# A change to a kernel

A Trainium2 kernel in raw Bass. Each change is traced through the code before it is run; then its result is given, and at the end why.

## The inputs

From the reference program:

~~~python
D_MODEL = 1024
BATCH = 1
SEQ = 2048
DEPTH = 1
HEAD_DIM = 64
RWKV_HEADS = 8
RWKV_WIDTH = RWKV_HEADS * HEAD_DIM
DECAY_LORA = 32
AAA_LORA = 32
ATTN_HEADS = 8
ATTN_WIDTH = ATTN_HEADS * HEAD_DIM
MIX_WIDTH = RWKV_WIDTH + ATTN_WIDTH
Q_RANK = 256
KV_RANK = 128
IDX_HEADS = 4
IDX_DIM = 64
TOPK_MAX = 256
Q_BLOCK = 128
NORM_EPS = 1e-6
LN_EPS = 1e-5
GN_EPS = 64e-5
SHIFT_SIZES = [RWKV_WIDTH, RWKV_WIDTH, RWKV_WIDTH, DECAY_LORA, AAA_LORA]
SHIFT_COLS = sum(SHIFT_SIZES)
IN_SIZES = [SHIFT_COLS, RWKV_WIDTH, Q_RANK, KV_RANK, IDX_DIM, IDX_HEADS, ATTN_WIDTH]
IN_COLS = sum(IN_SIZES)
SHIFT_SPLITS = np.cumsum(SHIFT_SIZES)[:-1].tolist()
IN_SPLITS = np.cumsum(IN_SIZES)[:-1].tolist()
N_MIXERS = 2
N_MEM = 256
MIX_WIDTH_2 = D_MODEL
MEM_HEADS = 4
MEM_WIDTH = MIX_WIDTH_2 // 4
MEM_HEAD_DIM = MEM_WIDTH // MEM_HEADS
MAIN_WIDTH = MIX_WIDTH_2 - MEM_WIDTH
MLA_HEADS = 12
QK_NOPE = 64
QK_ROPE = 32
V_HEAD = MAIN_WIDTH // MLA_HEADS
Q_LORA = (3 * D_MODEL) // 8
def setup_inputs(seed=0):
    out = dict(first_inputs(seed))
    for name, value in second_inputs(seed + 1).items():
        if name != "x":
            out[name + "_2"] = value
    return out
def setup_inputs(seed=0):
    import zlib
    import numpy as np
    out = dict(_drawn_inputs(seed))
    spreads = {}
    factors = {'k_k': 8.0,
     'gn_g': 2.846,
     'gn_b': 7.29,
     'q_norm_g': 6.982,
     'kv_norm_g': 8.0,
     'kidx_g': 7.654,
     'kidx_b': 8.0,
     'norm_g_l0_2': 8.0,
     'q_norm_g_l0_2': 8.0,
     'kv_norm_g_l0_2': 8.0,
     'mem_norm_g_l0_2': 8.0,
     'final_norm_g_2': 2.791}
    for name, (base, spread) in spreads.items():
        noise = np.random.default_rng([zlib.crc32(name.encode()), seed]).standard_normal(out[name].shape)
        drawn = base * np.exp(spread * noise) if base else spread * noise
        out[name] = __import__('jax').numpy.asarray(drawn.astype(out[name].dtype))
    for name, factor in factors.items():
        out[name] = (out[name] * factor).astype(out[name].dtype)
    return out
~~~

## The kernel

This version passes the check below. Parts that the changes do not touch are left out, as marked.

~~~python
import math
from contextlib import ExitStack
import numpy as np
import concourse.bass as bass
from concourse import mybir
F32 = mybir.dt.float32
FR = mybir.dt.float32r
BF16 = mybir.dt.bfloat16
I32 = mybir.dt.int32
ALU = mybir.AluOpType
ACT = mybir.ActivationFunctionType
AX = mybir.AxisListType.X
T = 2048
D = 1024
NT = T // 128
# ... lines 16 to 19 left out
N_EARLY = 4
# ... lines 21 to 33 left out
class Book:
# ... lines 35 to 39 left out
    def close(self):
        self.open = None
# ... lines 42 to 46 left out
        self.name, self.sem, self.by, self.at, self.book = name, sem, by, {}, book
    def up(self, *key):
        if not self.sem.known:
            assert key not in self.at, (self.name, key)
            self.sem.count += self.by
            self.at[key] = self.sem.count
            self.book.note("up", (id(self), key))
        return self.sem.handle, self.by
# ... lines 55 to 58 left out
    def then_inc(self, sem, by):
        return self
def each(ap):
    return math.prod(ap.shape[1:])
class Desk:
# ... lines 64 to 70 left out
    def wait_ge(self, signal, *key):
        if any(isinstance(k, int) and k < 0 for k in key):
            return
        if self.e is None:
            self.book.note("wait", (id(signal), key))
            return
        value = signal.at[key]
        if self.past.get(signal.sem, 0) < value:
            self.past[signal.sem] = value
            self.e.wait_ge(signal.sem.handle, value)
# ... lines 81 to 91 left out
    def dma(self, out, src):
        return self.e.dma_start(out, src) if self.e else self.idle(0.1, "dma")
    def mm(self, out, a, b, start=True, stop=True):
        if not self.e:
            part = (2 if a.shape[0] <= 64 else 1) * (2 if each(a) <= 64 else 1)
            return self.idle(0.00048 * each(b) / (2 if a.shape[0] <= 64 else 1) if a.dtype == FR else 0.03 + 0.0019 * max(64, each(b)) / part)
        return self.e.matmul(out, a, b, start=start, stop=stop, skip_group_check=True)
    def turn(self, out, src, ident):
        return self.e.transpose(out, src, ident) if self.e else self.idle(0.17)
    def act(self, out, src, f, bias=0.0, scale=1.0, acc=None):
        if not self.e:
            table = {ACT.Sqrt: "root", ACT.Exp: "exp", ACT.Tanh: "exp"}.get(f)
            return self.idle(0.1 + 0.00098 * each(out) + (0.19 if acc is not None else 0.0), table)
        if acc is None:
            return self.e.activation(out, src, f, bias=bias, scale=scale)
        return self.e.activation(out, src, f, bias=bias, scale=scale, accum_out=acc)
    def tt(self, out, a, b, op):
        return self.e.tensor_tensor(out, a, b, op) if self.e else self.vector(out)
    def ts(self, out, a, s1, s2, op0, op1=None):
        if not self.e:
            return self.vector(out)
        if op1 is None:
            return self.e.tensor_scalar(out, a, s1, None, op0)
        return self.e.tensor_scalar(out, a, s1, s2, op0, op1)
    def stt(self, out, a, s, b, op0, op1):
        if not self.e:
            return self.vector(out)
        return self.e.scalar_tensor_tensor(out=out, in0=a, scalar=s, in1=b, op0=op0, op1=op1)
# ... lines 120 to 123 left out
    def recip(self, out, a):
        return self.e.reciprocal(out, a) if self.e else self.vector(out, 0.15, 0.0063)
    def reduce(self, out, a, op, negate=False):
        return self.e.tensor_reduce(out, a, AX, op, negate=negate) if self.e else self.vector(a)
# ... lines 128 to 140 left out
class Order:
# ... lines 142 to 144 left out
    def bank(self, k, n=0):
# ... lines 146 to 154 left out
    def settle(self):
        place = {k: n for n, k in enumerate(self.pieces)}
        made = {x[1] for parts in self.books.values() for _, items in parts for x in items if x[0] == "up"}
        lanes = {}
        for engine, parts in self.books.items():
# ... lines 160 to 165 left out
        free, table, at = {e: 0.0 for e in lanes}, {e: "exp" for e in lanes}, {}
# ... lines 167 to 171 left out
        while any(lanes[e] for e in lanes):
# ... lines 173 to 196 left out
            last = t
            for y in items:
                if y[0] == "claim":
                    some = sorted((empty(n), n) for n in range(len(used)) if empty(n) is not None)[:len(y[1])]
# ... lines 201 to 205 left out
            for y in items:
                if y[0] == "op":
# ... lines 208 to 211 left out
                    last = t + (7.0 if y[2] == "dma" else 0.2)
# ... lines 213 to 218 left out
def spread(ap, n):
    return ap.unsqueeze(2).broadcast_to([ap.shape[0], ap.shape[1], n])
# ... lines 221 to 225 left out
def program(nc, A):
    ctx = ExitStack()
    with ctx:
# ... lines 229 to 246 left out
        big = ctx.enter_context(nc.psum_tensor("psum", [128, 4096], F32))
        bank = [big[:, 512 * i:512 * i + 512] for i in range(8)]
        scratch = {}
        for name, shape in (("q", [768, T]), ("sg", [512, T]), ("gaT", [512, T]), ("bon", [512, T]), ("ckvT", [128, T]), ("kidx", [128, T]),
# ... lines 251 to 253 left out
            scratch[name] = nc.dram_tensor("scr_" + name, shape, F32, kind="Internal").ap()
        for name, rows in (("hT", D), ("c2", 640), ("qn", 768), ("qr", 384), ("kn", 768)):
            for part in ("h", "l"):
                scratch[name + part] = nc.dram_tensor(f"scr_{name}{part}", [rows, T], F32, kind="Internal").ap()
        for name, rows in (("krr", 64), ("qm", 256), ("cos", 128), ("sin", 128)):
            scratch[name] = nc.dram_tensor("scr_" + name, [rows, T], F32, kind="Internal").ap()
        scratch["keys"] = nc.dram_tensor("scr_keys", [16, 128, 2, 512], F32, kind="Internal").ap()
        scratch["bias"] = nc.dram_tensor("scr_bias", [N_EARLY, 128, 1024], BF16, kind="Internal").ap()
        scratch["mrow"] = nc.dram_tensor("scr_mrow", [48, 4, 128], F32, kind="Internal").ap()
        def feat(name):
            return scratch[name].rearrange("(k p) t -> p k t", p=128)
# ... lines 265 to 276 left out
        class Stack:
            def __init__(self):
                self.c = ExitStack()
            def sb(self, name, shape, dt=F32):
                return self.c.enter_context(nc.sbuf_tensor(name, shape, dt))
            def two(self, name, shape, dt=F32, n=2):
                return [self.sb(f"{name}{i}", shape, dt) for i in range(n)]
# ... lines 284 to 297 left out
        SA = Stack()
# ... lines 299 to 304 left out
        under = Stack()
# ... lines 306 to 308 left out
        raw = SA.two("raw", [128, 4, 512])
# ... lines 310 to 356 left out
        def weave(weight, *lists):
            marked = []
            for n, x in enumerate(lists):
                at, all_ = 0.0, sum(weight(k) for k in x)
# ... lines 361 to 557 left out
        early.bank = lambda k, e: bank[4 + e]
# ... lines 559 to 666 left out
        def before(k, n=1):
# ... lines 668 to 767 left out
        def pe_a(q):
            q.wait_ge(d_cst)
            for k in q.pieces(turns_a):
# ... lines 771 to 786 left out
                elif what in ("half", "p"):
# ... lines 788 to 791 left out
                    h, wh, wl = xc[c % 2], wah[s % 4], wal[s % 4]
# ... lines 793 to 854 left out
        def act_a(q):
# ... lines 856 to 859 left out
            for k in q.pieces(turns_a):
# ... lines 861 to 925 left out
                elif what == "sum":
# ... lines 927 to 931 left out
                    q.act(rs[:, :], bank[small[k][0]], ACT.Sqrt, bias=eps[:, n // 2:n // 2 + 1],
                          scale=(1.0 / 256, 1.0 / 128, 1.0 / 64)[n]).then_inc(*a_act.up("sqrt", c, n))
# ... lines 934 to 1214 left out
        sb, two = P2.sb, P2.two
# ... lines 1216 to 1253 left out
        bias = two("bias", [128, T], BF16, n=3)
# ... lines 1255 to 1260 left out
        mx = two("mx", [128, 8], n=4)
# ... lines 1262 to 1376 left out
        late.bank = turns_2.bank
# ... lines 1378 to 1471 left out
        def pe_2(q):
            for k in q.pieces(turns_2):
# ... lines 1474 to 1580 left out
                elif what in ("gn0", "gn1", "gn2"):
                    i = k[1]
                    last = {"gn0": "yc", "gn1": "gv", "gn2": "yn"}[what]
# ... lines 1584 to 1662 left out
        def act_2(q):
            for k in q.pieces(turns_2):
# ... lines 1665 to 1697 left out
                elif what == "exp":
                    b, x = k[1:]
                    N = 128 * (nth(b) + 1)
                    for e in range(2):
                        p = Pb[pbuf(x, e)][:, 0:N]
                        q.wait_ge(t_dve, "max", b, x, e)
                        q.act(p, p, ACT.Exp, bias=mx[pbuf(x, e)][:, 4:5],
                              acc=sums(b)[:, 2 * x + e:2 * x + e + 1]).then_inc(*t_act.up("exp", b, x, e))
# ... lines 1706 to 1917 left out
        class Mix:
            def __init__(self, name, source, weight, resid, gain, top):
# ... lines 1920 to 1922 left out
                if top:
# ... lines 1924 to 1931 left out
                    later = two(f"{name}_r", [128, D])
# ... lines 1933 to 1945 left out
                    self.rest = sb(f"{name}_rest", [128, 512])
                    self.cs = two(f"{name}_cs", [128, 512])
# ... lines 1948 to 1958 stand in the diff
                    self.spare = two(f"{name}_s", [128, 2, 512], FR) + [sb(f"{name}_s2", [128, 2, 512])]
                    self.yh = two(f"{name}_yh", [128, 8, 128], FR)
                    self.yl = two(f"{name}_yl", [128, 8, 128], FR)
                    self.junk = sb(f"{name}_j", [128, D], BF16)
# ... lines 1963 to 1966 left out
                if top:
                    self.raw = [x[:, :] for x in self.o + self.g + self.x[1:3]]
                else:
                    self.raw = [x[:, :] for x in self.o[2:3] + self.g + early + self.o[0:1]]
                S.c.close()
                self.top = top
# ... lines 1973 to 1979 stand in the diff
                    order += [("half", last, 0), ("half", last, 1)]
# ... lines 1981 to 1987 stand in the diff
                        order += [("y", n), ("split", n), ("x", n)]
# ... lines 1989 to 2000 stand in the diff
                        if top:
                            order += [("second", n - 1), ("turn", n - 1, 0), ("turn", n - 1, 1), ("keep", n - 1)]
                    if top and n == 13:
# ... lines 2004 to 2012 stand in the diff
                return slice(128 * n, 128 * n + 128)
            def kept(self, i):
                if i < 4:
                    sl = slice(128 * i, 128 * i + 128)
                    return hc[0][:, 0, :, sl], hc[0][:, 1, :, sl]
                return self.hh[i % 2][:, :, :], self.hl[i % 2][:, :, :]
        def weight_upper(q, M, c):
            q.wait_ge(M.d_w[c], c)
# ... lines 2021 to 2027 stand in the diff
                q.wait_ge(e_dve, "y", 2 * i + 1)
            q.wait_ge(M.pe, "mm", i - 2, 1)
            q.act(M.yh[i % 2][:, :, :], M.y[i % 3][:, :, :], ACT.Copy).then_inc(*M.act.up("yh", i))
        def y_lower(q, M, i):
            q.wait_ge(M.act, "yh", i)
# ... lines 2033 to 2038 stand in the diff
                    c = k[1]
                    if c == 6 and M.top:
# ... lines 2041 to 2055 stand in the diff
                    if i == 10 and M.top:
                        q.dma(raw_w[0][:, :, :], A["w_in2"][0]).then_inc(*d_w4[0].up(0))
                elif k[0] == "x":
                    i = k[1]
                    if M.top and i == 0:
                        continue
                    if M.top and i in (1, 2):
                        q.wait_ge(M.dve, "wl", 5 + i)
# ... lines 2064 to 2079 left out
                elif k[0] == "keep" and k[1] > 3:
# ... lines 2081 to 2084 left out
                    q.dma(feat("hTh")[:, :, sl], M.hh[i % 2].bitcast(F32)[:, :, :]).then_inc(*M.d_hh[i % 2].up(i))
                    q.wait_ge(M.dve, "hl", i, 1)
                    q.wait_ge(M.d_hl[i % 2], max(i - 2, 3) if i > 5 else -1)
                    q.dma(feat("hTl")[:, :, sl], M.hl[i % 2].bitcast(F32)[:, :, :]).then_inc(*M.d_hl[i % 2].up(i))
# ... lines 2089 to 2106 left out
                    q.wait_ge(M.d_cs[e], 3)
            for i in range(NT - 3, NT):
# ... lines 2109 to 2127 stand in the diff
                    i, n = k[1], k[2]
                    b = bank[2 * (i % 2) + n]
                    h, l = M.yh[i % 2], M.yl[i % 2]
                    sl = slice(512 * n, 512 * n + 512)
                    q.wait_ge(M.dve, "yl", i)
# ... lines 2133 to 2140 stand in the diff
                    t.then_inc(*M.pe.up("mm", i, n))
                elif k[0] == "turn":
# ... lines 2143 to 2153 left out
        def mix_act(q, M):
            q.dma(M.gf[:, :], M.gain).then_inc(*M.d_g.up())
            if M.top:
                q.dma(M.g2[:, :], A["g_row2"]).then_inc(*M.d_g2.up())
            if M.top:
                q.dma(M.raw[7], M.weight[7]).then_inc(*M.d_w[7].up(7))
            for k in q.pieces(M.order):
                if k[0] == "w":
# ... lines 2162 to 2167 stand in the diff
                    i = k[1]
                    q.wait_ge(M.dve, "o", i, 1)
                    q.wait_ge(M.act, "sq", i - 1)
                    q.act(M.junk[:, :], M.o[i % 3][:, :], ACT.Square, acc=M.ss[:, i:i + 1]).then_inc(*M.act.up("sq", i))
                elif k[0] == "second":
# ... lines 2173 to 2175 left out
                    q.act(M.hjunk[:, :], M.g[i % 3][:, :], ACT.Square, acc=M.hss[:, i:i + 1]).then_inc(*M.act.up("hsq", i))
                elif k[0] == "turn":
# ... lines 2178 to 2181 left out
                    q.act(M.kept(i)[0][:, 4 * j:4 * j + 4, :], quads(bank[4 + (2 * i + j) % 4]), ACT.Copy).then_inc(*M.act.up("hh", i, j))
                elif k[0] == "first4":
                    q.wait_ge(M.dve, "arg", 3, 1)
                    q.wait_ge(d_w4[0], 0)
                    q.act(w4h[0][:, :, :], raw_w[0][:, :, :], ACT.Copy).then_inc(*b_act.up("wh", 0))
# ... lines 2187 to 2191 left out
        def mix_dve(q, M):
            for k in q.pieces(M.order):
# ... lines 2194 to 2205 stand in the diff
                    i, n = k[1], k[2]
                    sl = slice(512 * n, 512 * n + 512)
# ... lines 2208 to 2246 left out
                elif k[0] == "angle" and k[3] == 1:
# ... lines 2248 to 2266 left out
                    q.stt(M.rest[:, :], M.turns[:, :], -c1, M.ang[:, :], ALU.mult, ALU.add).then_inc(*M.dve.up("rest1", c, f))
                    q.wait_ge(M.dve, "rest1", c, f)
                    q.stt(M.rest[:, :], M.turns[:, :], -c2, M.rest[:, :], ALU.mult, ALU.add).then_inc(*M.dve.up("rest2", c, f))
# ... lines 2270 to 2273 left out
                    q.ts(M.rest[:, :], M.rest[:, :], 3.1415925, -3.1415925, ALU.min, ALU.max).then_inc(*M.dve.up("arg", c, f))
        def mix_pool(q, M):
# ... lines 2276 to 2283 stand in the diff
                    q.ts(M.ss[:, NT + i:NT + i + 1], M.ss[:, i:i + 1], 1.0 / D, 1e-6, ALU.mult, ALU.add).then_inc(*M.pool.up("ms", i))
                    q.wait_ge(M.pool, "ms", i)
                    q.tt(M.ss[:, 2 * NT + i:2 * NT + i + 1], M.ss[:, NT + i:NT + i + 1], neghalf[:, 0:1],
                         ALU.pow).then_inc(*M.pool.up("rs", i))
                elif k[0] == "second":
# ... lines 2289 to 2329 left out
        for half_ in range(2):
# ... lines 2331 to 2343 left out
            at = order_4.index(("p", s0, 2 * half_ + 1))
# ... lines 2345 to 2409 left out
        def pe_4(q):
            for k in order_4:
                if k[0] == "p":
# ... lines 2413 to 2415 left out
                    h, wh, wl = hc[c % 3], w4h[s % 5], w4l[s % 5]
# ... lines 2417 to 2442 left out
        def act_4(q):
            for k in order_4:
# ... lines 2445 to 2486 left out
                elif k[0] == "sum":
# ... lines 2488 to 2492 left out
                    q.act(z4[:, :], bank[5 + n % 2], ACT.Sqrt, bias=half[:, 20:21],
                          scale=1.0 / (256 if g else 384)).then_inc(*b_act.up("sqrt", g, c))
# ... lines 2495 to 2550 left out
        vm = P6.sb("vm", [128, 2, 256])
        SH = Stack()
# ... lines 2553 to 2561 left out
        rot1 = SH.two("rot1", [128, 512])
        rot2 = SH.two("rot2", [128, 512])
        eh = SH.two("eh", [128, 512], FR, n=5)
        wqh = SH.sb("wqh", [128, 12, 3, 128], FR)
        wql = SH.sb("wql", [128, 12, 3, 128], FR)
# ... lines 2567 to 2572 stand in the diff
        d_sel = landing("sel")
        SH.c.close()
        P6.c.close()
        H0.c.close()
# ... lines 2577 to 2598 left out
        after = order_h.index(("qr", 3, 1))
# ... lines 2600 to 2650 left out
        def sp_heads(q):
            for k in q.pieces(turns_h):
# ... lines 2653 to 2667 left out
                elif k[0] in ("qn", "qr2", "kn"):
# ... lines 2669 to 2671 left out
                    rows = slice(128 * t, 128 * t + 128)
# ... lines 2673 to 2876 left out
        def pool_heads(q):
            for k in q.pieces(turns_h):
# ... lines 2879 to 2882 left out
                q.ts(mss[:, 2 + i:3 + i], mss[:, i:i + 1], 1.0 / D, 1e-6, ALU.mult, ALU.add).then_inc(*m_pool.up("ms", i))
                q.wait_ge(m_pool, "ms", i)
                q.tt(mss[:, 4 + i:5 + i], mss[:, 2 + i:3 + i], neghalf[:, 0:1], ALU.pow).then_inc(*m_pool.up("rs", i))
        S5 = Stack()
# ... lines 2887 to 2892 left out
        for x, some in (("KNh", KNh), ("KNl", KNl), ("QNl", QNl), ("QRl", QRl), ("QNh", QNh), ("QNl", QNl), ("QRh", QRh), ("QRl", QRl)):
# ... lines 2894 to 2896 left out
        all5 = [S5.two(f"all{i}", [128, 2, 512]) for i in range(2)]
        rc5 = S5.sb("rc5", [128, 4, 128])
        Pm = S5.two("Pm", [128, 512])
        PTm = S5.two("PTm", [128, 4, 128])
        mx5 = S5.two("mx5", [128, 8], n=4)
# ... lines 2902 to 2907 stand in the diff
        msc = 0.125
        d_knh, d_knl, d_qnh, d_qnl, d_qrh, d_qrl = (landings("knh", 2), landings("knl", 2), landings("qnh", 3), landings("qnl", 3),
                                                    landings("qrh", 3), landings("qrl", 3))
        d_gat, d_y5, d_qm, d_gam = landings("gat", 2), landings("y5", 2), landings("qm", 2), landings("gam", 2)
        d_neg, d_mrow = landings("neg", 2), landings("mrow", 4)
        q_pe, q_act, q_dve, q_pool = signal("q_pe"), signal("q_act"), signal("q_dve"), signal("q_pool")
        e_pe, e_act, e_dve = signal("e_pe"), signal("e_act"), signal("e_dve")
        NUN = 24
        NST = 8 * NUN
# ... lines 2917 to 2920 left out
        order_5 = [("gat", 0), ("load", 1)]
        passes = passes[16:]
        for g in range(NST + 8):
# ... lines 2924 to 2934 left out
            order_5 += with_row(now[:many - 1])
            if 1 < g < NST + 2:
# ... lines 2937 to 2945 stand in the diff
                if r == 1:
                    order_5.append(("fold", u - 1))
                order_5.append(("acc", g - 2))
            if u and r == 2:
                order_5 += [("half", u - 1, 0), ("half", u - 1, 1)]
# ... lines 2951 to 2985 left out
        def zero_row(q, i, a):
            ps = slice(64 * a + 32, 64 * a + 64)
            rows, ones = QRl[i][ps, :].rearrange("p (n t) -> p n t", n=8), rep(one[ps, :], 8)
# ... lines 2989 to 2993 left out
        mix2 = Mix("m2", "y2T", A["w_out2"], scratch["x1"], A["final_g2"], False)
        qmh.append(mix2.spare[0])
        qml.append(mix2.spare[1])
        gam.append(mix2.spare[2])
        done = order_5.index(("acc", NST - 1)) + 1
        end_5 = order_5[done:]
        assert [k[0] for k in end_5] == ["half"] * 2 + ["sum"] + ["rc"] * 4 + ["out"]
# ... lines 3001 to 3012 stand in the diff
            for w in range(2):
                q.dma(scratch["y2T"][64 * h:64 * h + 64, columns(u, w)].rearrange("p (a t) -> p a t", a=4),
                      y5[u % 2][64 * w:64 * w + 64, :, :]).then_inc(*d_y5[u % 2].up(u, w))
        def load_memory(q, m):
            sl = slice(512 * m, 512 * m + 512)
# ... lines 3018 to 3024 stand in the diff
        def sum_pe(q, u):
            q.wait_ge(q_dve, "y0", u)
# ... lines 3027 to 3029 left out
            t.then_inc(*q_pe.up("sum", u))
        def end_dve(q, k):
            u = k[1]
            if k[0] == "rc":
                x = k[2]
                q.wait_ge(q_pe, "sum", u)
                if x == 0:
                    q.wait_ge(q_dve, "y", u - 1)
                q.recip(rc5[:, x, :], bank[6 + u % 2][:, 128 * x:128 * x + 128]).then_inc(*q_dve.up("rc", u, x))
            else:
                q.wait_ge(q_dve, "rc", u, 3)
                q.tt(y5[u % 2][:, :, :], y5[u % 2][:, :, :], rc5[:, :, :], ALU.mult).then_inc(*q_dve.up("y", u))
        def weight_after_heads(q, c):
            p = NST // 2 - 1 if c > 3 else NST // 2 - 2
            q.wait_ge(q_pe, "pv", p, 1)
            q.wait_ge(q_pool, "add", 2 * p + 1)
            weight_lower(q, mix2, c)
        def half_pool(q, u, w):
            a = all5[u % 2][w]
# ... lines 3049 to 3055 stand in the diff
            m, ts_ = i // 4, slice(128 * (i % 4), 128 * (i % 4) + 128)
# ... lines 3057 to 3063 stand in the diff
                        ps = slice(64 * e, 64 * e + 64)
                        t = q.mm(bank[4 + e][:, 0:256], Q[m % 2][ps, j, ts_], K[ps, j, :], x == 0, x == 2)
                t.then_inc(*e_pe.up("s", n))
            elif k[0] == "m2":
                q.wait_ge(e_dve, "p", n)
                if n == 0:
                    q.wait_ge(q_dve, "rc", NUN - 2, 3)
                q.wait_ge(e_act, "x", n - 1)
                for a in range(4):
                    t = q.turn(bank[6][:, 128 * a:128 * a + 128], Pm[n % 2][:, 128 * a:128 * a + 128], ident)
# ... lines 3074 to 3083 stand in the diff
                        t = q.mm(value_bank(n)[64 * e:64 * e + 64, 0:128], vm[:, a, 128 * j + 64 * e:128 * j + 64 * e + 64],
                                 PTm[n % 2][:, 2 * e + a, :], a == 0, a == 1)
                t.then_inc(*e_pe.up("v", n))
        def memory_act(q, k):
            if k[0] == "mq":
# ... lines 3089 to 3104 stand in the diff
                q.wait_ge(e_pe, "v", n - 2)
                q.act(PTm[n % 2][:, :, :], quads(bank[6]), ACT.Copy).then_inc(*e_act.up("x", n))
        def memory_dve(q, k):
# ... lines 3108 to 3132 stand in the diff
                q.wait_ge(d_gam[m % 2], m)
                if n == 0:
                    q.wait_ge(q_pe, "pv", NST // 2 - 1, 1)
                q.wait_ge(mix2.dve, "yl", i - 3)
                q.stt(mix2.y[i % 3][:, 6 + j, :], value_bank(n)[:, 0:128], 0.5, gam[m % 2][:, j, ts_], ALU.mult,
                      ALU.mult).then_inc(*e_dve.up("y", n))
        def sp_5(q):
            for k in order_5:
                if k[0] == "load":
                    load_heads(q, k[1], "l" if k[1] == 1 else "hl")
                elif k[0] == "gat":
                    u = k[1]
                    if u == NUN - 1:
# ... lines 3146 to 3156 left out
                    store_heads(q, k[1])
                elif k[0] == "early":
# ... lines 3159 to 3164 stand in the diff
        def max_at(n):
            return (4, 6)[n % 2] if n < 16 else 4
        def max_nope(q, v, b, x):
# ... lines 3168 to 3172 left out
            if n == 0:
                q.wait_ge(h_dve, "krl", 3)
                q.wait_ge(m_act, "vm", 1)
# ... lines 3176 to 3188 left out
        def pe_5(q):
            for k in order_5:
# ... lines 3191 to 3222 left out
                elif what == "pv":
# ... lines 3224 to 3228 left out
                    q.wait_ge(q_act, "exp", 2 * p + 1, 1)
# ... lines 3230 to 3232 left out
                            t = q.mm(bank[6 + u % 2][64 * w:64 * w + 64, :], V[c // 8][:, c % 8, 64 * h:64 * h + 64], PT[(2 * p + w) % 4][:, a, :],
                                     j == 0 and a == 0, j == 3 and a == 3)
# ... lines 3235 to 3241 stand in the diff
                if k[0] == "s":
                    g = k[1]
                    q.wait_ge(q_pe, "pv", g // 2 - 2, 1)
# ... lines 3245 to 3247 left out
                    for e in range(2):
                        q.wait_ge(q_pe, "s", g, e)
                        q.act(PT[g % 4][:, 2 * e:2 * e + 2, :], big[:, 1024 * e:1024 * e + 1024].rearrange("p (a b) -> p a b", a=2), ACT.Exp,
# ... lines 3251 to 3256 stand in the diff
            q.wait_ge(q_pe, "max", v, b, x)
            q.wait_ge(q_dve, "neg", v - 2)
            at = 512 * max_at(num_max[(v, b, x)])
            q.reduce(m8[v % 2][:, 2 * b + x:2 * b + x + 1], big[:, at:at + 1024], ALU.max, True).then_inc(*q_dve.up("max", v, b, x))
            if (b, x) == (3, 1):
# ... lines 3262 to 3264 left out
                q.tt(negm[v % 2][:, :], m[:, :, 0], m[:, :, 1], ALU.min).then_inc(*q_dve.up("neg", v))
        def dve_5(q):
            for k in order_5:
# ... lines 3268 to 3270 left out
                elif what == "acc":
                    g = k[1]
                    u, w = g // 8, g % 2
                    if g % 8 > 1:
                        q.wait_ge(q_pool, "add", g)
                        if g % 8 > 3:
                            q.wait_ge(q_dve, "acc", g - 2)
                        q.tt(all5[u % 2][w][:, :, :], all5[u % 2][w][:, :, :], part5[w][:, :, :], ALU.add).then_inc(*q_dve.up("acc", g))
                elif what == "fold":
                    u = k[1]
                    q.wait_ge(q_pe, "pv", 4 * u + 3, 1)
                    q.wait_ge(d_gat[u % 2], u, 1)
                    q.wait_ge(d_y5[u % 2], u - 2, 1)
# ... lines 3284 to 3291 stand in the diff
            for i in (1, 2):
                for a in range(2):
                    zero_row(q, i, a).then_inc(*q_pool.up("zero", i, a))
                    q.wait_ge(q_pool, "zero", i, a)
            for k in order_5:
                if k[0] == "s":
# ... lines 3298 to 3300 left out
                    q.wait_ge(q_act, "exp", g, 1)
                    if g == 2:
                        q.wait_ge(ended["sp"], 4)
                    if g % 8 < 2:
                        q.wait_ge(q_pe, "sum", u - 2)
                        q.tt(all5[u % 2][w][:, :, :], p[:, 0:2, :], p[:, 2:4, :], ALU.add).then_inc(*q_pool.up("add", g))
                    else:
                        if g % 8 > 3:
                            q.wait_ge(q_dve, "acc", g - 2)
                        elif u:
                            q.wait_ge(q_dve, "acc", 8 * u - 2 + w)
# ... lines 3312 to 3380 left out
def arrange(inp):
# ... lines 3382 to 3420 left out
    low = np.tile(np.stack([g["w_up"][0], g["a_up"][0]], axis=1), (3, 1, 1))
# ... lines 3422 to 3439 left out
def kernel(**inputs):
# ... lines 3441 to 3444 left out
    A = {k: nc.dram_tensor("in_" + k, a.shape, mybir.dt.from_np(a.dtype), kind="ExternalInput").ap()
         for k, a in arrays.items()}
    A["out"] = nc.dram_tensor("out_0", (T, D), F32, kind="ExternalOutput").ap()
# ... lines 3448 to 3450 left out
~~~

## The check

Each version is built for the chip and then run in the instruction-level simulator with its race detector on. The run must end, and the outputs must be finite and agree with the reference within bounds. A version can fail by a data race, a semaphore race, a deadlock, NaN or inf, wrong values, a read of memory that it has not written, or a refusal by the build. The simulator fills memory that was never written with NaN and refuses most reads of bytes that still belong to an earlier tile.

## Change 1, to the kernel above

~~~diff
--- before.py
+++ after.py
@@ -1948,11 +1948,16 @@
                     self.d_g2, self.d_pos, self.d_cs = landing(name + "g2"), landing(name + "pos"), landings(name + "cs", 2)
                     self.d_hh, self.d_hl = landings(name + "hh", 2), landings(name + "hl", 2)
                 else:
-                    self.y = two(f"{name}_y", [128, 8, 128], n=3)
+                    self.gf = sb(f"{name}_g", [128, D])
+                    later = two(f"{name}_y", [128, 8, 128])
                     self.x = two(f"{name}_r", [128, D], n=3)
+                    under = Stack()
+                    under.sb(f"{name}_past", [128, D])
+                    self.first_h = under.sb(f"{name}_fh", [128, 8, 128], FR)
+                    under.c.close()
                     self.o = two(f"{name}_o", [128, D], n=3)
                     self.g = two(f"{name}_q", [128, D], n=3)
-                    self.gf = sb(f"{name}_g", [128, D])
+                    self.y = [sb(f"{name}_y2", [128, 8, 128])] + later
                     under = Stack()
                     early = under.two(f"{name}_e", [128, D], n=3)
                     under.c.close()
@@ -1973,7 +1978,6 @@
                 self.d_g, self.d_w = landing(name + "g"), landings(name + "w", 8)
                 self.d_y, self.d_r, self.d_o = landings(name + "y", 3), landings(name + "r", 3), landings(name + "o", 3)
                 self.pe, self.act, self.dve, self.pool = [signal(f"{name}_{e}") for e in ("pe", "act", "dve", "pool")]
-                self.low = [self.pool if not top and c > 4 else self.dve for c in range(8)]
                 order = []
                 if not top:
                     last = 23
@@ -1981,7 +1985,7 @@
                 def memory(t):
                     some = [("m3", t - 2)] if 1 < t < 2 * NT + 2 else []
                     some += [("m2", t - 1)] if 0 < t < 2 * NT + 1 else []
-                    some += [("m1", t)] if t < 2 * NT else []
+                    some += [("m1", t), ("p", t)] if t < 2 * NT else []
                     return some + ([("mq", (t + 5) // 8)] if t % 8 == 3 and t + 5 < 2 * NT else [])
                 for n in range(NT + 4):
                     if n < NT:
@@ -1989,12 +1993,13 @@
                     if top and n < 4:
                         order += [("w", 2 * n), ("w", 2 * n + 1)]
                     if n == 0 and not top:
-                        order += [("m3", 0)] + memory(3) + [("w", c) for c in range(3, 8)]
+                        order += [("m1", 2), ("p", 2), ("w", 4), ("mm0", 0), ("m2", 2), ("m1", 3), ("p", 3), ("w", 5), ("mm0", 1), ("mq", 1)]
+                        order += memory(4) + [("w", 6), ("w", 7), ("mm0", 2)] + memory(5) + [("mm0", 3)]
                     if n < NT:
                         for x in range(2):
-                            order += ([] if top else memory(2 * n + x + 4)) + [("mm", n, x)]
-                            if not top and (n, x) == (0, 0):
-                                order += [("sum", last)] + [("rc", last, z) for z in range(4)] + [("out", last)]
+                            order += ([] if top or n == 0 else memory(2 * n + x + 4)) + [("mm", n, x)]
+                        if n == 0 and not top:
+                            order += [("sum", last)] + [("rc", last, z) for z in range(4)] + [("out", last)]
                         order.append(("norm", n))
                     if 0 < n <= NT:
                         order += [("store", n - 1)]
@@ -2004,9 +2009,9 @@
                         order += [("first4",)]
                     if top and 4 <= n < 12:
                         order += [("angle", (n - 4) // 2, (n - 4) % 2, x) for x in range(3)]
-                lanes = {"y": "y", "x": "x", "split": "split", "w": "w", "mm": "mm", "norm": "norm", "store": "store", "second": "second",
+                lanes = {"y": "y", "x": "x", "split": "split", "w": "w", "mm": "mm", "mm0": "mm", "norm": "norm", "store": "store", "second": "second",
                          "turn": "turn", "keep": "store", "first4": "first4", "half": "end", "sum": "end", "rc": "end", "out": "end",
-                         "mq": "mq", "m1": "m1", "m2": "m2", "m3": "m3"}
+                         "mq": "mq", "m1": "m1", "m2": "m2", "m3": "m3", "p": "p"}
                 self.order = Order(order, lambda k: lanes.get(k[0], "angle"), as_listed=() if top else ("pe",))
             def rows_of(self, i):
                 n = (i + 4) % NT if self.top else i
@@ -2021,7 +2026,7 @@
             q.act(M.wh[:, c, :], M.raw[c], ACT.Copy).then_inc(*M.act.up("wh", c))
         def weight_lower(q, M, c):
             q.wait_ge(M.act, "wh", c)
-            q.tt(M.wl[:, c, :], M.raw[c], M.wh[:, c, :].bitcast(F32), ALU.subtract).then_inc(*M.low[c].up("wl", c))
+            q.tt(M.wl[:, c, :], M.raw[c], M.wh[:, c, :].bitcast(F32), ALU.subtract).then_inc(*M.dve.up("wl", c))
         def y_upper(q, M, i):
             q.wait_ge(M.d_y[i % 3], i)
             if not M.top:
@@ -2033,6 +2038,20 @@
             q.wait_ge(M.pe, "mm", i - 2, 1)
             q.tt(M.yl[i % 2][:, :, :], M.y[i % 3][:, :, :], M.yh[i % 2].bitcast(F32)[:, :, :],
                  ALU.subtract).then_inc(*M.dve.up("yl", i))
+        def first_parts(M):
+            return (M.yh[0], M.yl[0]) if M.top else (M.first_h, first_l)
+        def rows_upper(q, j):
+            at = slice(6, 8) if j else slice(0, 6)
+            if j:
+                q.wait_ge(e_dve, "y", 1)
+            else:
+                q.wait_ge(mix2.d_y[0], 0)
+            q.act(mix2.first_h[:, at, :], mix2.y[0][:, at, :], ACT.Copy).then_inc(*mix2.act.up("rows", j))
+        def rows_lower(q, j):
+            at = slice(6, 8) if j else slice(0, 6)
+            q.wait_ge(mix2.act, "rows", j)
+            t = q.tt(first_l[:, at, :], mix2.y[0][:, at, :], mix2.first_h.bitcast(F32)[:, at, :], ALU.subtract)
+            t.then_inc(*(mix2.dve.up("yl", 0) if j else mix2.dve.up("rows")))
         def mix_sp(q, M):
             for k in q.pieces(M.order):
                 if k[0] == "w":
@@ -2041,15 +2060,12 @@
                         q.dma(M.raw[c], M.weight[c]).then_inc(*M.d_w[c].up(c))
                 elif k[0] == "y":
                     i = k[1]
-                    if M.top and i < 3:
+                    if M.top and i < 3 or i == 0:
                         continue
                     q.wait_ge(M.dve, "yl", i - 3)
                     if M.top:
                         q.dma(M.y[i % 3][:, :, :], feat(M.source)[:, :, M.rows_of(i)]).then_inc(*M.d_y[i % 3].up(i))
                     else:
-                        if i == 0:
-                            q.wait_ge(d_y5[0], NUN - 2, 1)
-                            q.wait_ge(d_y5[1], NUN - 3, 1)
                         if i == NT // 2:
                             q.wait_ge(d_y5[1], NUN - 1, 1)
                         q.dma(M.y[i % 3][:, 0:6, :], feat(M.source)[:, 0:6, M.rows_of(i)]).then_inc(*M.d_y[i % 3].up(i))
@@ -2109,19 +2125,21 @@
                 q.wait_ge(M.d_o[i % 3], i)
         def mix_pe(q, M):
             for k in q.pieces(M.order):
-                if k[0] == "mm" and k[1] == 0:
-                    x = k[2]
-                    h, l = M.yh[0], M.yl[0]
-                    q.wait_ge(M.dve, "yl", 0)
-                    for c in range(4 * x, 4 * x + 4):
-                        q.wait_ge(M.low[c], "wl", c)
+                if k[0] == "mm0" or M.top and k == ("mm", 0, 0):
+                    h, l = first_parts(M)
+                    if M.top or k[1] == 3:
+                        q.wait_ge(M.dve, "yl", 0)
+                    else:
+                        q.wait_ge(mix2.dve, "rows")
+                    for c in range(8) if M.top else range(2 * k[1], 2 * k[1] + 2):
+                        q.wait_ge(M.dve, "wl", c)
                         last = []
                         for n in range(2):
                             sl = slice(512 * n, 512 * n + 512)
                             q.mm(bank[n], h[:, c, :], M.wh[:, c, sl], c == 0, False)
                             q.mm(bank[n], h[:, c, :], M.wl[:, c, sl], False, False)
                             last.append(q.mm(bank[n], l[:, c, :], M.wh[:, c, sl], False, c == 7))
-                    if x:
+                    if M.top or k[1] == 3:
                         for n in range(2):
                             last[n].then_inc(*M.pe.up("mm", 0, n))
                 elif k[0] == "mm" and k[1]:
@@ -2133,8 +2151,10 @@
                     q.wait_ge(M.dve, "o", i - 2, n)
                     if not M.top and i == 1:
                         q.wait_ge(e_dve, "y", 3 - 2 * n)
+                    if not M.top and (i, n) == (2, 1):
+                        q.wait_ge(e_dve, "y", 5)
                     for c in range(8):
-                        q.wait_ge(M.low[c], "wl", c)
+                        q.wait_ge(M.dve, "wl", c)
                         q.mm(b, h[:, c, :], M.wh[:, c, sl], c == 0, False)
                         q.mm(b, h[:, c, :], M.wl[:, c, sl], False, False)
                         t = q.mm(b, l[:, c, :], M.wh[:, c, sl], False, c == 7)
@@ -2162,6 +2182,8 @@
                     weight_upper(q, M, k[1])
                 elif k[0] in ("mq", "m1", "m2"):
                     memory_act(q, k)
+                elif k == ("split", 0) and not M.top:
+                    rows_upper(q, 1)
                 elif k[0] == "split":
                     y_upper(q, M, k[1])
                 elif k[0] == "norm":
@@ -2194,12 +2216,14 @@
                 if k[0] == "w":
                     if M.top:
                         weight_lower(q, M, k[1])
-                    elif k[1] < 5:
+                    else:
                         weight_after_heads(q, k[1])
-                elif k[0] in ("mq", "m1", "m2", "m3"):
+                elif k[0] in ("mq", "m1", "p", "m3"):
                     memory_dve(q, k)
                 elif k[0] in ("rc", "out"):
                     end_dve(q, k)
+                elif k == ("split", 0) and not M.top:
+                    rows_lower(q, 1)
                 elif k[0] == "split":
                     y_lower(q, M, k[1])
                 elif k[0] == "mm":
@@ -2276,8 +2300,6 @@
             for k in q.pieces(M.order):
                 if k[0] == "half":
                     half_pool(q, *k[1:])
-                elif k[0] == "w" and not M.top and k[1] > 4:
-                    weight_after_heads(q, k[1])
                 elif k[0] == "norm":
                     i = k[1]
                     q.wait_ge(M.act, "sq", i)
@@ -2567,6 +2589,7 @@
         el = SH.two("el", [128, 512], FR, n=5)
         mss = SH.sb("mss", [128, 6])
         sel = SH.sb("sel", [64, 128])
+        SH.sb("past_lower", [128, 896])
         m8 = SH.two("m8", [128, 8])
         negm = SH.two("negm", [128, 4], FR)
         kml = SH.sb("kml", [128, 2, 256], FR)
@@ -2902,6 +2925,7 @@
         qmh = [S5.sb("qmh0", [128, 2, 512], FR)]
         qml = [S5.sb("qml0", [128, 2, 512], FR)]
         gam = [S5.sb("gam0", [128, 2, 512])]
+        first_l = S5.sb("first_l", [128, 8, 128], FR)
         S5.c.close()
         P5.c.close()
         sc = 1.0 / math.sqrt(96.0)
@@ -2937,9 +2961,11 @@
                 order_5.append(("pv", g // 2 - 1, g % 2))
             if u and r == 3:
                 order_5.append(("sum", u - 1))
-            if u and r > 3:
+            if u and u < NUN - 1 and r > 3 or u == NUN and r > 3:
                 order_5.append(("rc", u - 1, r - 4))
-            if u and r == 7:
+            if u == NUN - 1 and r in (4, 5):
+                order_5 += [("rc", u - 1, 2 * r - 8), ("rc", u - 1, 2 * r - 7)]
+            if u and r == (5 if u == NUN - 1 else 7):
                 order_5.append(("out", u - 1))
             order_5 += with_row(now[many - 1:])
             if 1 < g < NST + 2:
@@ -3001,12 +3027,12 @@
         order_5 = order_5[:done]
         order_5.insert(order_5.index(("s", 8 * NUN - 6)), ("early",))
         order_5.insert(order_5.index(("s", NST - 6)) + 1, ("mq", 0))
-        for k, some in ((("s", NST - 3), [("m1", 0)]), (("s", NST - 2), [("m1", 1)]), (("out", NUN - 2), [("m2", 0)]),
-                        (("pv", NST // 2 - 1, 0), [("m2", 1), ("m1", 2)])):
+        for k, some in ((("s", NST - 3), [("m1", 0)]), (("acc", NST - 5), [("p", 0)]), (("s", NST - 2), [("m2", 0), ("m1", 1)]),
+                        (("acc", NST - 4), [("p", 1)]), (("s", NST - 1), [("m2", 1)])):
             at = order_5.index(k) + 1
             order_5[at:at] = some
-        at = order_5.index(("fold", NUN - 1))
-        order_5[at:at] = [("w", c) for c in range(3)]
+        at = order_5.index(("pv", NST // 2 - 1, 1))
+        order_5[at:at + 1] = [("rows",)] + [("w", c) for c in range(4)] + [order_5[at], ("m3", 0), ("m3", 1)]
         def store_heads(q, u):
             h = u // 2
             q.wait_ge(q_dve, "y", u)
@@ -3018,7 +3044,7 @@
             q.wait_ge(e_pe, "s", 8 * (m - 1) - 1)
             if m == 1:
                 for c in range(4, 7):
-                    q.wait_ge(mix2.low[c], "wl", c)
+                    q.wait_ge(mix2.dve, "wl", c)
             q.dma(qml[m % 2].bitcast(F32)[:, :, :], feat("qm")[:, :, sl]).then_inc(*d_qm[m % 2].up(m))
             q.wait_ge(e_dve, "y", 8 * (m - 1) - 1)
             q.dma(gam[m % 2][:, :, :], feat("gT")[:, 6:8, sl]).then_inc(*d_gam[m % 2].up(m))
@@ -3049,7 +3075,7 @@
             q.wait_ge(q_dve, "acc", 8 * u + 6 + w)
             q.tt(a[:, 0, :], a[:, 0, :], a[:, 1, :], ALU.add).then_inc(*q_pool.up("half", u, w))
         def value_bank(n):
-            return bank[3 - n // 2] if n < 4 else bank[7]
+            return bank[3 - n // 2] if n < 6 else bank[7]
         def memory_pe(q, k):
             n = k[1]
             i, j = divmod(n, 2)
@@ -3057,7 +3083,7 @@
             if k[0] == "m1":
                 if n == 0:
                     q.wait_ge(q_dve, "max", *seq_max[-1])
-                q.wait_ge(e_act, "exp", n - 1)
+                q.wait_ge(e_dve, "p", n - 1)
                 q.wait_ge(e_dve, "qml", m)
                 for x, (Q, K) in enumerate(((qmh, kmh), (qmh, kml), (qml, kmh))):
                     for e in range(2):
@@ -3074,14 +3100,16 @@
                 t.then_inc(*e_pe.up("t", n))
             else:
                 q.wait_ge(e_act, "x", n)
-                q.wait_ge(e_dve, "y", n - 1)
+                q.wait_ge(e_dve, "y", n - 2)
                 if n == 0:
                     q.wait_ge(q_act, "exp", NST - 1, 1)
                 if n == 4:
+                    q.wait_ge(mix2.dve, "o", 0, 1)
+                if n == 6:
                     q.wait_ge(q_dve, "rc", NUN - 1, 3)
                 for a in range(2):
                     for e in range(2):
-                        t = q.mm(value_bank(n)[64 * e:64 * e + 64, 0:128], vm[:, a, 128 * j + 64 * e:128 * j + 64 * e + 64],
+                        t = q.mm(value_bank(n)[64 * e:64 * e + 64, 128 * j:128 * j + 128], vm[:, a, 128 * j + 64 * e:128 * j + 64 * e + 64],
                                  PTm[n % 2][:, 2 * e + a, :], a == 0, a == 1)
                 t.then_inc(*e_pe.up("v", n))
         def memory_act(q, k):
@@ -3089,16 +3117,14 @@
                 m = k[1]
                 q.wait_ge(d_qm[m % 2], m)
                 q.wait_ge(e_pe, "s", 8 * (m - 1) - 1)
-                q.act(qmh[m % 2][:, :, :], qml[m % 2].bitcast(F32)[:, :, :], ACT.Copy).then_inc(*e_act.up("qmh", m))
+                q.act(qmh[m % 2][:, :, :], qml[m % 2].bitcast(F32)[:, :, :], ACT.Copy, scale=msc).then_inc(*e_act.up("qmh", m))
                 return
             n = k[1]
             if k[0] == "m1":
-                p, mx = Pm[n % 2], mx5[n % 4]
+                mx = mx5[n % 4]
                 q.wait_ge(e_dve, "neg", n)
-                q.wait_ge(e_pe, "t", n - 2)
                 for e in range(2):
-                    t = q.act(p[:, 256 * e:256 * e + 256], bank[4 + e][:, 0:256], ACT.Exp, bias=mx[:, 2 + e:3 + e], scale=msc,
-                              acc=mx[:, 4 + e:5 + e])
+                    t = q.act(bank[4 + e][:, 0:256], bank[4 + e][:, 0:256], ACT.Exp, bias=mx[:, e:e + 1], acc=mx[:, 2 + e:3 + e])
                 t.then_inc(*e_act.up("exp", n))
             else:
                 q.wait_ge(e_pe, "t", n)
@@ -3108,25 +3134,25 @@
             if k[0] == "mq":
                 m = k[1]
                 q.wait_ge(e_act, "qmh", m)
-                q.tt(qml[m % 2][:, :, :], qml[m % 2].bitcast(F32)[:, :, :], qmh[m % 2].bitcast(F32)[:, :, :],
-                     ALU.subtract).then_inc(*e_dve.up("qml", m))
+                q.stt(qml[m % 2][:, :, :], qml[m % 2].bitcast(F32)[:, :, :], msc, qmh[m % 2].bitcast(F32)[:, :, :],
+                      ALU.mult, ALU.subtract).then_inc(*e_dve.up("qml", m))
                 return
             n = k[1]
             i, j = divmod(n, 2)
             p, mx = Pm[n % 2], mx5[n % 4]
+            pair = big[:, 2048:3072].rearrange("p (a b) -> p a b", a=2)[:, :, 0:256]
             if k[0] == "m1":
                 q.wait_ge(e_pe, "s", n)
                 q.wait_ge(e_dve, "p", n - 4)
-                q.reduce(mx[:, 0:2], big[:, 2048:3072].rearrange("p (a b) -> p a b", a=2)[:, :, 0:256], ALU.max).then_inc(*e_dve.up("m", n))
-                q.wait_ge(e_dve, "m", n)
-                q.ts(mx[:, 2:4], mx[:, 0:2], -msc, None, ALU.mult).then_inc(*e_dve.up("neg", n))
+                q.reduce(mx[:, 0:2], pair, ALU.max, True).then_inc(*e_dve.up("neg", n))
+            elif k[0] == "p":
+                q.wait_ge(e_act, "exp", n)
+                q.wait_ge(e_pe, "t", n - 2)
+                q.recip(mx[:, 4:6], mx[:, 2:4]).then_inc(*e_dve.up("r", n))
+                q.wait_ge(e_dve, "r", n)
+                q.tt(p.rearrange("p (a b) -> p a b", a=2), pair, spread(mx[:, 4:6], 256), ALU.mult).then_inc(*e_dve.up("p", n))
             elif k[0] == "m2":
-                q.wait_ge(e_act, "exp", n)
-                q.recip(mx[:, 6:8], mx[:, 4:6]).then_inc(*e_dve.up("r", n))
-                q.wait_ge(e_dve, "r", n)
-                for e in range(2):
-                    t = q.ts(p[:, 256 * e:256 * e + 256], p[:, 256 * e:256 * e + 256], mx[:, 6 + e:7 + e], None, ALU.mult)
-                t.then_inc(*e_dve.up("p", n))
+                return
             else:
                 m, ts_ = i // 4, slice(128 * (i % 4), 128 * (i % 4) + 128)
                 q.wait_ge(e_pe, "v", n)
@@ -3134,7 +3160,7 @@
                 if n == 0:
                     q.wait_ge(q_pe, "pv", NST // 2 - 1, 1)
                 q.wait_ge(mix2.dve, "yl", i - 3)
-                q.stt(mix2.y[i % 3][:, 6 + j, :], value_bank(n)[:, 0:128], 0.5, gam[m % 2][:, j, ts_], ALU.mult,
+                q.stt(mix2.y[i % 3][:, 6 + j, :], value_bank(n)[:, 128 * j:128 * j + 128], 0.5, gam[m % 2][:, j, ts_], ALU.mult,
                       ALU.mult).then_inc(*e_dve.up("y", n))
         def sp_5(q):
             for k in order_5:
@@ -3159,6 +3185,9 @@
                     q.wait_ge(q_pe, "s", NST - 9, 1)
                     for c in range(7):
                         q.dma(mix2.raw[c], mix2.weight[c]).then_inc(*mix2.d_w[c].up(c))
+            q.wait_ge(d_y5[0], NUN - 2, 1)
+            q.wait_ge(d_y5[1], NUN - 3, 1)
+            q.dma(mix2.y[0][:, 0:6, :], feat("y2T")[:, 0:6, 0:128]).then_inc(*mix2.d_y[0].up(0))
             q.wait_ge(q_pe, "s", NST - 1, 1)
             q.dma(mix2.raw[7], mix2.weight[7]).then_inc(*mix2.d_w[7].up(7))
             q.wait_ge(q_pe, "pv", NST // 2 - 1, 1)
@@ -3235,7 +3264,7 @@
                     t.then_inc(*q_pe.up("pv", p, x))
                 elif what == "sum":
                     sum_pe(q, k[1])
-                elif what in ("m1", "m2"):
+                elif what in ("m1", "m2", "m3"):
                     memory_pe(q, k)
         def act_5(q):
             for k in order_5:
@@ -3251,6 +3280,8 @@
                               scale=sc).then_inc(*q_act.up("exp", g, e))
                 elif k[0] in ("mq", "m1", "m2"):
                     memory_act(q, k)
+                elif k[0] == "rows":
+                    rows_upper(q, 0)
                 elif k[0] == "w":
                     weight_upper(q, mix2, k[1])
         def max_dve(q, v, b, x):
@@ -3284,8 +3315,10 @@
                     q.stt(y5[u % 2][:, :, :], quads(bank[6 + u % 2]), 0.5, gat[u % 2][:, :, :], ALU.mult, ALU.mult).then_inc(*q_dve.up("y0", u))
                 elif what in ("rc", "out"):
                     end_dve(q, k)
-                elif what in ("mq", "m1", "m2"):
+                elif what in ("mq", "m1", "p", "m3"):
                     memory_dve(q, k)
+                elif what == "rows":
+                    rows_lower(q, 0)
                 elif what == "w":
                     weight_after_heads(q, k[1])
         def pool_5(q):
~~~

### Trace

1. Hunks in order.
- Mix buffers: `gf` moves first. `y[1:3]` sit before `x`. `first_h` overlays the second [128, D] slot under `o`, which is `o[1]`. `y[0]` comes after `g`.
- `low` is removed, so all `wl` increments are on `dve`.
- Order: `p` pieces are added, the `mm0` quarters (banks 0 and 1) are interleaved with memory work, and the last `sum/rc/out` follow them.
- `rows_upper` and `rows_lower` build the first block in two parts, 0:6 and 6:8.
- SP: the load of `y[0]` moves to `sp_5`. PE: `mm0` and a wait for `y` 5. ACT, DVE and Pool get new dispatch.
- `past_lower` and `first_l` are placed in SBUF.
- `rc`/`out` of unit 22 move earlier, and memory pieces 0 and 1 are re-placed in `order_5`.
- `value_bank` and the value columns change, and the wait `y` n-1 becomes n-2.
- Softmax: exp in place in banks 4 and 5, then a normalising product into `Pm`. `msc` moves into q.

2. Softmax operands. `q.act(bank[4 + e][:, 0:256], bank[4 + e][:, 0:256], ACT.Exp...)` has an fp32 output in PSUM, which ScalarE may write. The DVE product reads `pair` from PSUM and `spread(mx[:, 4:6], 256)` from SBUF, so only one tensor input is in PSUM. The max is now `mx[:, 0:2]`, the sums 2:4 and the reciprocals 4:6, written by `neg`, `exp` and `r` before each read. With msc = 0.125 in both parts of q, upper plus lower equals the scaled q, so the values agree.

3. Can PE overwrite banks 4 and 5 before the product? `m1` waits `q.wait_ge(e_dve, "p", n - 1)`. For n=1 it waits for p 0, which waits for exp 0. For n=8 it waits for p 7. The chain DVE neg, ACT exp, DVE p, PE m1 closes this. `Pm[n % 2]` is guarded by `q.wait_ge(e_pe, "t", n - 2)`.

4. Does `order_5` lock? After s 189 comes m1 0, after acc 187 comes p 0, after s 190 come m2 0 and m1 1, after acc 188 comes p 1, and after s 191 comes m2 1. PE's m2 0 waits for p 0, which needs exp 0, listed before it on ACT. Its bank 6 wait is `rc` 22,3, now issued at r=5 (g=189), ahead of g=190. No cycle appears.

5. First block. `rows_upper(0)` waits `d_y[0]`, whose DMA is issued after `d_y5[0]` 22 and `d_y5[1]` 21. Token block 0 needs only even units, the last of which is 22. Part 1 waits `e_dve` "y" 1. PE quarters 0 to 2 read chunks 0:6 after "rows", and quarter 3 reads chunks 6:8 after "yl" 0. Every chunk has a writer before its read. `first_h` lies in `o[1]`. The raw list is `o[2]`, `g`, `early`, `o[0]`, so it avoids that slot, and `o[1]` gets its result only after mm 1, behind mm 0 on PE. Which head-phase buffers lie beneath `y[0]`, `first_h` and `first_l` is in left-out lines.

6. Does mq 1 lock against w 6? `load_memory(1)` waits for `wl` 4, 5 and 6, while mq 1 is listed before w 6. The two are in separate lanes of `Order`, and `as_listed` names only "pe" here. PE does nothing for mq, and its first use of m=1 is n=8. The earlier version also listed mq 1 ahead of w 4. The listing forces no cycle.

7. Bank 1 and `mm0`. `mm0` accumulates in banks 0 and 1 until quarter 3. Values 2 and 3, issued between quarters, use bank 2. Value 4 uses bank 1 and waits `q.wait_ge(mix2.dve, "o", 0, 1)`. The matmul (2, 1), which returns to bank 1, waits for y 5. The matmuls (1, 0) and (1, 1) wait for y 3 and y 1. Value 6 in bank 7 waits for `rc` 23,3. These hand-overs cover the whole bank.

8. Values within one pair. `value_bank(0)` and `value_bank(1)` are both `bank[3]`. The columns are `128 * j:128 * j + 128`, so 0:128 for n=0 and 128:256 for n=1. Do the starts damage anything? `first_mm` of n=1 clears bits and not data, and group 0 is already finished, so the numbers survive.

9. Is the PE write of n=1 ordered against the DVE read of n=0? DVE reads `value_bank(0)[:, 0:128]` after e_pe v 0 and signals y 0. PE for n=1 waits `q.wait_ge(e_act, "x", n)` and `q.wait_ge(e_dve, "y", n - 2)`. The second has key -1 and returns at once. Could x 1 imply y 0? x 1 needs t 1, which needs p 1 on DVE. `order_5` puts p 1 after acc 188 and m3 0 after pv (95, 1), so p 1 precedes y 0. The wait of n=0 for exp 191 adds nothing from y. After v 0, PE goes directly to v 1 in bank 3 while DVE may be reading bank 3.

10. Do the partitions differ? Both values write 64e for e = 0 and 1, so all four quadrants, and DVE reads all 128 partitions. The Trainium skill (PSUM) says a TensorE write and a VectorE access to one bank and quadrant collide even at disjoint columns, and that the guard must be by bank and quadrant. Disjoint columns do not help.

11. A middle trip: n=3, bank 2. PE waits x 3 and y 1. x 3 depends on p 3, which the list puts before DVE's m3 2 in `memory(4)`. Nothing forces y 2 first. Later: n=7 and n=6 share bank 7. PE waits y 5 and x 7, the latter behind p 7 from t=7, and DVE's m3 6 is listed at t=8. The last pair, n=31 and n=30, also in bank 7, has the same form with y 29. The old wait on y n-1 excluded every one of these.

12. Remaining places. The single `dve` counter for `wl` keeps increments on one engine. `mm` 2 uses `yh[0]` and `yl[0]`, whose writers wait for mm 0. y 3 reuses `y[0]` after "yl" 0, which follows the DVE "rows" part in program order. No second fault follows from the printed lines.

13. Weighing. The pair sharing in steps 9 to 11 is an unordered PE write and DVE read in one bank and the same quadrants, met first at n=0 and n=1. Numbers, waits and operands otherwise hold. The forecast is a race reported as a PSUM bank conflict. The remaining doubt is whether the detector compares banks or only bytes, since the bytes themselves are disjoint and would give correct values.

Verdict before the run: it fails with a data race (chance of passing: 40 in 100).

### Result

The version failed with a data race.

~~~text
PsumBankConflict: PSUM bank conflict (core 0): DVE READ(psum) and the earlier PE WRITE(psum) both use PSUM bank 3, partitions 0-31, and nothing orders them: the earlier instruction is PE instruction #21949 and engine DVE is only synchronized with PE instructions through #21946.
Prior Instruction I-44316 :  PE Matmult out=[dt.float32@psum_set+1664:[[4096, 64], [1, 128]]] in=[dt.float32@PTm1_set+128:[[512, 128], [1, 128]], dt.float32@vm_set+384:[[512, 128], [1, 64]]] start_tensor_calc=False stop_tensor_calc=True tile_size=(128, 64) tile_position=(0, 0) 
Current Instruction I-18420 : DVE TensorScalarPtr wait:S[s_d_kidx]>=1031 out=[dt.float32@m2_y2_set+768:[[1024, 128], [1, 128]]] in=[dt.float32@psum_set+1536:[[4096, 128], [1, 128]], 0.5, dt.float32@gam0_set:[[1024, 128], [1, 128]]] op0=AluOpType.mult reverse0=False op1=AluOpType.mult reverse1=False apply_transpose=False is_tensor_scalar_addr=False is_scalar_tensor_tensor=True is_tensor_tensor_scan=False negate_second_output=False  update:S[s_d_qx0]++1
~~~

## Trying a fix

Step 9 found this fault. PE I-44316 at psum_set+1664 is a value 1 matmul; DVE I-18420 reads value 0 at psum_set+1536. Both use bank 3. DVE knows PE through #21946, not #21949. Value n must wait for y n-1, which also covers the pairs of step 11.

~~~diff
--- before.py
+++ after.py
@@ -3101,5 +3101,5 @@
             else:
                 q.wait_ge(e_act, "x", n)
-                q.wait_ge(e_dve, "y", n - 2)
+                q.wait_ge(e_dve, "y", n - 1)
                 if n == 0:
                     q.wait_ge(q_act, "exp", NST - 1, 1)
~~~

Waiting for y n-1 puts every value write behind the DVE read of the preceding value, including the pairs in banks 3, 2 and 1 and all later values in bank 7. y n-1 needs v n-1, already earlier on PE, and a yl several blocks back, so no cycle is visible. The remaining risk is a later race, in the residual or store buffers on left-out lines, that the first stop hid. A pass is likely. Chance of passing: 80 in 100.

The patched version passed the check.

The pass bears out that ordering by `y` n-1 is enough in the simulator; the patched version was not run on a chip. The patch cures the fault. It gives up the overlap of value n with the DVE read of n-1, which is more order than the bank needs only where the bank changes, at n = 2, 4 and 6. The separate columns stay. No other place to mend shows in the printed lines.

## Why change 1 failed

A PE write and a DVE read need an order by bank and quadrant, whether or not their bytes overlap: the Trainium skill's PSUM page gives the rule. Before the change both values of a pair already shared a bank, and `q.wait_ge(e_dve, "y", n - 1)` protected them. Separate columns do not replace that wait.

A chip would be harmed too if the accesses overlap in time: the page reports PSUM_COLLISION and wrong read data (this kernel on a chip: not run).

The trace in hindsight. The forecast was right. Step 9 decided it, and step 10 supplied the bank and quadrant rule. Step 13's doubt, "whether the detector compares banks or only bytes", is settled: it compares banks. The pairs of step 11 are not reported, the run having stopped earlier. That step lists only values of one pair, but in bank 7 the changed wait leaves out neighbours across pairs too: value 8 waited for y 6, not for the read of value 7. For the values after 1 this argues from the list: the order in which DVE runs their pieces is settled in partly left-out lines of `Order`, so whether another wait happens to order them is not shown. Step 12's "No second fault follows from the printed lines" stands if all these count as one fault. Step 5 left the memory beneath the new buffers to left-out lines; the patched version, which passed, keeps those placements.

To carry over. When a wait between two of PE, ACT and DVE is loosened, check that all their accesses to one PSUM bank and quadrant, reads and writes alike, are still ordered, whichever columns they use. Here n-2 in place of n-1 left out the neighbour in the same bank, first at n=1, where the key is -1 and the wait returns at once.
